# A change to a kernel

A Trainium2 kernel in Tile. Each change is traced through the code before it is run; then its result is given, and at the end why.

## The inputs

From the reference program:

~~~python
D_MODEL = 1024
BATCH = 1
SEQ = 512
DEPTH = 2
N_MIXERS = 2
N_SSD = (DEPTH + 1) // 2
N_GMLP = DEPTH // 2
SSD_EXPAND = 2
SSD_INNER = SSD_EXPAND * D_MODEL
SSD_HEADDIM = 64
SSD_HEADS = SSD_INNER // SSD_HEADDIM
SSD_GROUPS = 8
SSD_STATE = 128
SSD_CONV_DIM = SSD_INNER + 2 * SSD_GROUPS * SSD_STATE
SSD_IN_DIM = 2 * SSD_INNER + 2 * SSD_GROUPS * SSD_STATE + SSD_HEADS
CONV_K = 4
CHUNK = 128
DT_MIN = 0.001
DT_MAX = 0.1
GMLP_INNER = 2 * D_MODEL
GMLP_GROUPS = 16
GMLP_GROUP_DIM = GMLP_INNER // GMLP_GROUPS
GMLP_CHUNK = 128
FFN_DIM = int(math.ceil((8 * D_MODEL / 3) / 256) * 256)
PLE_DIM = 256
RMS_EPS = 1e-6
LN_EPS = 1e-5
kernel_name = 'hybrid_ssd_gmlp_trunk'
_first_inputs = setup_inputs
_narrow_inputs = setup_inputs
~~~

The reference program's inputs, by name, type and shape:

~~~text
x: float32 [1, 512, 1024]
p: float32 [2, 1, 512, 256]
norm_mix: float32 [2, 1024]
norm_ffn: float32 [2, 1024]
ssd_w_in: float32 [1, 1024, 6176]
ssd_conv_w: float32 [1, 4, 4096]
ssd_conv_b: float32 [1, 4096]
ssd_dt_bias: float32 [1, 32]
ssd_a_log: float32 [1, 32]
ssd_d: float32 [1, 32]
ssd_norm_w: float32 [1, 2048]
ssd_w_out: float32 [1, 2048, 1024]
gmlp_w_in: float32 [1, 1024, 4096]
gmlp_b_in: float32 [1, 4096]
gmlp_ln_w: float32 [1, 2048]
gmlp_ln_b: float32 [1, 2048]
gmlp_w_s: float32 [1, 16, 128, 128]
gmlp_b_s: float32 [1, 16, 128]
gmlp_w_out: float32 [1, 2048, 1024]
ffn_w_gate: float32 [2, 1024, 2816]
ffn_w_up: float32 [2, 1024, 2816]
ffn_w_down: float32 [2, 2816, 1024]
ple_w_proj: float32 [2, 256, 1024]
ple_norm: float32 [2, 1024]
ple_gate_norm: float32 [2, 1024]
ple_w_gate: float32 [2, 1024, 1024]
final_norm: float32 [1024]
~~~

## The kernel

This version passes the check below.

~~~python
from contextlib import ExitStack
import concourse.bass as bass
import concourse.tile as tile
from concourse import mybir
from concourse.masks import make_identity
from concourse._compat import with_exitstack
F32 = mybir.dt.float32
F32R = mybir.dt.float32r
AF = mybir.ActivationFunctionType
ALU = mybir.AluOpType
P = 128
S = 512
DM = 1024
KD = DM // P
FF = 2816
NCH = 4
SI = 2048
RMS_EPS = 1e-6
LN_EPS = 1e-5
PRI = 400
def f32(ap):
    return ap.bitcast(F32)
class Weights:
    def __init__(self, tc, raw_pool, hl_pool, ahead=2):
        self.tc, self.nc, self.raw_pool, self.hl_pool, self.ahead = tc, tc.nc, raw_pool, hl_pool, ahead
        self.raws, self.units = [], []
        self.loaded = self.split = self.taken = 0
        self.tiles = {}
    def add(self, dmas, views):
        r = len(self.raws)
        self.raws.append([dmas, None])
        for v in views:
            self.units.append((r, v))
    def _load(self, r):
        while self.loaded <= min(r, len(self.raws) - 1):
            raw = self.raw_pool.tile([P, 2048], F32, tag="wraw", name=f"wraw{self.loaded}")
            for dst, src in self.raws[self.loaded][0]:
                self.nc.sync.dma_start(out=dst(raw), in_=src)
            self.raws[self.loaded][1] = raw
            self.loaded += 1
    def _split(self, i):
        nc = self.nc
        while self.split <= min(i, len(self.units) - 1):
            n = self.split
            r, view = self.units[n]
            self._load(r + 1)
            src = view(self.raws[r][1])
            a, b = src.shape[1], src.shape[2]
            hi = self.hl_pool.tile([P, 1024], F32R, tag="whi", name=f"whi{n}")
            lo = self.hl_pool.tile([P, 1024], F32R, tag="wlo", name=f"wlo{n}")
            hi = hi[:, : a * b].rearrange("p (a b) -> p a b", b=b)
            lo = lo[:, : a * b].rearrange("p (a b) -> p a b", b=b)
            nc.scalar.activation(hi, src, AF.Copy)
            (nc.vector if n > 1 else nc.gpsimd).tensor_tensor(lo, src, f32(hi), op=ALU.subtract)
            self.tiles[n] = (hi, lo)
            self.split += 1
    def get(self, n=1, ahead=None):
        i = self.taken
        with self.tc.high_priority(offset=min(PRI, 50 * i)):
            self._split(i + max(n, self.ahead) if ahead is None else i + n - 1 + ahead)
        self.taken += n
        return [self.tiles.pop(i + j) for j in range(n)]
@with_exitstack
def trunk(ctx: ExitStack, tc: tile.TileContext, x, p, norm_mix, norm_ffn, ssd_w_in, ssd_conv_w,
          ssd_conv_b, ssd_dt_bias, ssd_a_log, ssd_d, ssd_norm_w, ssd_w_out, gmlp_w_in, gmlp_b_in,
          gmlp_ln_w, gmlp_ln_b, gmlp_w_s, gmlp_b_s, gmlp_w_out, ffn_w_gate, ffn_w_up, ffn_w_down,
          ple_w_proj, ple_norm, ple_gate_norm, ple_w_gate, final_norm, out):
    nc = tc.nc
    act = nc.scalar.activation
    tt = nc.vector.tensor_tensor
    stt = nc.vector.scalar_tensor_tensor
    mm = nc.tensor.matmul
    cp = ctx.enter_context(tc.tile_pool(name="cp", bufs=1))
    hp = ctx.enter_context(tc.tile_pool(name="hp", bufs=1))
    raw_pool = ctx.enter_context(tc.tile_pool(name="wr", bufs=2))
    hl_pool = ctx.enter_context(tc.tile_pool(name="wh", bufs=3))
    wk = ctx.enter_context(tc.tile_pool(name="wk", bufs=1))
    psp = ctx.enter_context(tc.tile_pool(name="psp", bufs=8, space=bass.MemoryType.PSUM))
    names = iter(range(10**6))
    BUFS = {"zs": 4, "acc": 2, "xsT": 4, "BT": 1, "CT": 2, "Btok": 1, "xdt": 2, "xdd": 1,
            "prev": 1, "x3": 1, "csb": 2, "lm": 2, "cbm": 1, "yt": 1, "u": 2, "sq": 2, "rs": 2}
    def work(tag, dt=F32):
        return wk.tile([P, S], dt, tag=tag, name=f"{tag}_{next(names)}", bufs=BUFS[tag])
    def slot(tag, dt=F32):
        return hp.tile([P, S], dt, tag=tag, name=f"{tag}_{next(names)}")
    sets = ["x", "g"]
    def xslot(k):
        return slot(f"{sets[0]}h{k}", F32R), slot(f"{sets[0]}l{k}", F32R)
    def gslot(k):
        return slot(f"{sets[1]}h{k}", F32R), slot(f"{sets[1]}l{k}", F32R)
    def bank():
        return psp.tile([P, S], F32, tag="ps", name=f"ps_{next(names)}")
    W = Weights(tc, raw_pool, hl_pool)
    def add_cols(src, col, kb, cols, units=None):
        v = src.rearrange("(k p) n -> p k n", p=P)
        W.add([(lambda t, kb=kb, cols=cols: t[:, : kb * cols].rearrange("p (k n) -> p k n", n=cols),
                v[:, :, col : col + cols])],
              [lambda t, kb=kb, cols=cols, m=m: t[:, : kb * cols].rearrange("p (k n) -> p k n", n=cols)
               [:, :, m * P : (m + 1) * P] for m in range(cols // P)])
    def add_proj(i):
        v = ple_w_proj[i].rearrange("(k p) n -> p k n", p=P)
        W.add([(lambda t: t.rearrange("p (k n) -> p k n", n=DM), v)],
              [lambda t, m=m: t.rearrange("p (k n) -> p k n", n=DM)[:, :, m * S : (m + 1) * S] for m in range(2)])
    def add_rows(src, row, kb):
        v = src[row * P : (row + kb) * P].rearrange("(k p) n -> p k n", p=P)
        W.add([(lambda t: t.rearrange("p (k n) -> p k n", n=DM), v)],
              [lambda t, m=m: t.rearrange("p (k n) -> p k n", n=DM)[:, :, m * S : (m + 1) * S] for m in range(2)])
    def add_halves(src, col, n):
        for j in range(n):
            for h2 in range(2):
                v = src[h2 * S : (h2 + 1) * S, col + j * S : col + (j + 1) * S]
                W.add([(lambda t: t.rearrange("p (k n) -> p k n", n=S), v.rearrange("(k p) n -> p k n", p=P))],
                      [lambda t, m=m: t.rearrange("p (k n) -> p k n", n=S)[:, 2 * m : 2 * m + 2] for m in range(2)])
    w_in0 = ssd_w_in[0]
    w_in0v = w_in0.rearrange("(k p) n -> p k n", p=P)
    def add_ffn(i):
        for part in FFN_PARTS:
            for j in range(part[0], part[1], 2):
                if i and j == 8:
                    add_proj(1)
                add_cols(ffn_w_gate[i], j * P, KD, 256)
                add_cols(ffn_w_up[i], j * P, KD, 256)
            kb = part[1] - part[0]
            for m in range(4):
                add_cols(ffn_w_down[i][part[0] * P : part[1] * P], m * 256, kb, 256)
    FFN_PARTS = ((0, 8), (8, 16), (16, 22))
    def add_dt():
        v128 = lambda t: t[:, :1024].rearrange("p (k n) -> p k n", n=P)
        W.add([(lambda t: v128(t)[:, :, :32], w_in0v[:, :, 6144:6176]),
               (lambda t: v128(t)[:, :, 32:], w_in0v[:, :, 6048:6144])], [v128])
    def add_group(g):
        W.add([(lambda t: t.rearrange("p (k n) -> p k n", n=256)[:, :, :P], w_in0v[:, :, 4096 + g * P : 4096 + (g + 1) * P]),
               (lambda t: t.rearrange("p (k n) -> p k n", n=256)[:, :, P:], w_in0v[:, :, 5120 + g * P : 5120 + (g + 1) * P])],
              [lambda t, m=m: t.rearrange("p (k n) -> p k n", n=256)[:, :, m * P : (m + 1) * P] for m in range(2)])
        if g == 5:
            for m in range(4):
                add_cols(ssd_w_out[0][0:1024], m * 256, 8, 256)
        if g == 0:
            add_dt()
        add_cols(w_in0, 2048 + g * 256, KD, 256)
        add_cols(w_in0, g * 256, KD, 256)
    for g in range(8):
        add_group(g)
    for m in range(4):
        add_cols(ssd_w_out[0][1024:1792], m * 256, 6, 256)
    add_proj(0)
    add_rows(ssd_w_out[0], 14, 2)
    add_ffn(0)
    for m in range(4):
        add_cols(ple_w_gate[0], m * 256, KD, 256)
    add_halves(gmlp_w_in[0], 2048, 4)
    for half in range(2):
        for j in range(4):
            add_cols(gmlp_w_in[0], half * 1024 + j * 256, KD, 256)
        for m in range(4):
            add_cols(gmlp_w_out[0][half * 1024 : (half + 1) * 1024], m * 256, 8, 256)
    add_ffn(1)
    add_halves(ple_w_gate[1], 0, 2)
    ident = cp.tile([P, P], F32, name="ident")
    make_identity(nc, ident)
    ones = cp.tile([P, P], F32, name="ones")
    nc.vector.memset(ones, 1.0)
    ones_r = cp.tile([P, P], F32R, name="ones_r")
    nc.vector.tensor_copy(ones_r, ones)
    U = cp.tile([P, P], F32, name="U")
    nc.gpsimd.memset(U, 1.0)
    nc.gpsimd.affine_select(out=U, in_=U, pattern=[[1, P]], compare_op=ALU.is_ge, fill=0.0, base=0, channel_multiplier=-1)
    Lm = cp.tile([P, P], F32, name="Lm")
    nc.gpsimd.memset(Lm, 1.0)
    nc.gpsimd.affine_select(out=Lm, in_=Lm, pattern=[[-1, P]], compare_op=ALU.is_gt, fill=0.0, base=0, channel_multiplier=1)
    eps6 = cp.tile([P, 1], F32, name="eps6")
    nc.vector.memset(eps6, RMS_EPS)
    eps5 = cp.tile([P, 1], F32, name="eps5")
    nc.vector.memset(eps5, LN_EPS)
    rowN, rowA, rowB, rowC = work("csb")[:, :P], work("Btok")[:, :P], work("cbm")[:, :P], work("prev")[:, :P]
    nc.scalar.dma_start(out=rowN[:16], in_=norm_mix.rearrange("i (b q) -> (i b) q", q=P))
    x_tok = []
    for c in range(NCH):
        a, b = slot(f"gh{2 * c}"), slot(f"gh{2 * c + 1}")
        nc.sync.dma_start(out=a, in_=x[0, c * P : (c + 1) * P, :S])
        nc.sync.dma_start(out=b, in_=x[0, c * P : (c + 1) * P, S:])
        x_tok.append((a, b))
    W._load(0)
    q = nc.sync
    q.dma_start(out=rowA, in_=ssd_conv_w[0].rearrange("j (b q) -> (j b) q", q=P))
    nc.vector.memset(rowB[:32], 0.0)
    for dst, src in (((16, 32), norm_ffn.rearrange("i (b q) -> (i b) q", q=P)),
                     ((32, 64), ssd_conv_b[0].rearrange("(b q) -> b q", q=P)),
                     ((64, 80), ssd_norm_w[0].rearrange("(b q) -> b q", q=P)),
                     ((80, 96), ple_norm.rearrange("i (b q) -> (i b) q", q=P)),
                     ((112, 128), ple_gate_norm.rearrange("i (b q) -> (i b) q", q=P))):
        q.dma_start(out=rowB[dst[0] : dst[1]], in_=src)
    d2 = cp.tile([P, 2], F32, name="d2")
    q.dma_start(out=d2[96:112], in_=ssd_d[0].rearrange("(b h) -> b h", h=2))
    nc.vector.tensor_copy(rowB[96:112].rearrange("b (h e) -> b h e", e=64),
                          d2[96:112].unsqueeze(2).to_broadcast([16, 2, 64]))
    dtb = cp.tile([P, 32], F32, name="dtb")
    q.dma_start(out=dtb, in_=ssd_dt_bias.partition_broadcast(P).rearrange("q o h -> q (o h)"))
    for dst, src in (((0, 8), final_norm.rearrange("(b q) -> b q", q=P)),
                     ((8, 24), gmlp_b_in[0, 0:2048].rearrange("(b q) -> b q", q=P)),
                     ((24, 40), gmlp_ln_w[0].rearrange("(b q) -> b q", q=P)),
                     ((40, 56), gmlp_ln_b[0].rearrange("(b q) -> b q", q=P))):
        q.dma_start(out=rowC[dst[0] : dst[1]], in_=src)
    p_tok = [None, None]
    def load_p(i, t):
        for j in range(2):
            nc.gpsimd.dma_start(
                out=t[j].rearrange("q (c d) -> q c d", d=256),
                in_=p[i, 0, j * 256 : (j + 1) * 256].rearrange("(c q) d -> q c d", q=P))
        p_tok[i] = t
    def tr(ps, src):
        nc.tensor.transpose(ps, src, ident)
    pcols = cp.tile([P, 4, P], F32, name="pcols")
    def mm3(ps, wh, wl, xh, xl, start, stop):
        mm(ps, wh, xh, start=start, stop=False)
        mm(ps, wh, xl, start=False, stop=False)
        mm(ps, wl, xh, start=False, stop=stop)
    def split(src, hi, lo):
        act(hi, src, AF.Copy)
        tt(lo, src, f32(hi), op=ALU.subtract)
    def stat(accum, eps, tag="BT"):
        hi, lo = work(tag, F32R), work("rs", F32R)
        split(accum, hi, lo)
        ps = bank()
        mm(ps, ones_r, lo, start=True, stop=False)
        mm(ps, ones_r, hi, start=False, stop=True)
        rs = work("rs")
        act(rs, ps, AF.Sqrt, bias=eps)
        nc.vector.reciprocal(rs, rs)
        return rs
    def rstd_tok(accum, eps=eps6):
        t = wk.tile([P, NCH, 2], F32, tag="rt", name=f"rt_{next(names)}", bufs=4)
        ps = bank()
        for c in range(NCH):
            mm(ps[:, 2 * c : 2 * c + 2], accum[:, c * P : (c + 1) * P], ones[:, :2], start=True, stop=True)
        flat = t.rearrange("q c o -> q (c o)")
        act(flat, ps[:, : 2 * NCH], AF.Sqrt, bias=eps)
        nc.vector.reciprocal(flat, flat)
        return t
    def on_rows(t, copy=nc.scalar.copy):
        ps = bank()
        for c in range(NCH):
            tr(ps[:, c * P : (c + 1) * P], t[:, c, 0:1].to_broadcast([P, P]))
        rs = work("rs")
        copy(rs, ps)
        return rs
    def embed_p(i, spare):
        for kb in range(2):
            ps = bank()
            for c in range(NCH):
                tr(ps[:, c * P : (c + 1) * P], p_tok[i][c // 2][:, (c % 2) * 256 + kb * P : (c % 2) * 256 + (kb + 1) * P])
            t = work("acc")
            nc.vector.tensor_copy(t, ps)
            split(t, *spare[kb])
    def ple_embed(i, spare):
        (ph, pl) = zip(*spare)
        E, accum = [], None
        for m2 in range(2):
            (wh, wl), = W.get()
            for mi in range(4):
                m = m2 * 4 + mi
                ps = bank()
                for k in range(2):
                    mm3(ps, wh[:, k, mi * P : (mi + 1) * P], wl[:, k, mi * P : (mi + 1) * P], ph[k], pl[k], k == 0, k == 1)
                e = slot(f"e{m}")
                nc.vector.tensor_scalar_mul(e, ps, pcol(80 + i * 8 + m))
                if accum is None:
                    accum = work("yt")
                    act(accum, ps, AF.Square, scale=1.0 / 32)
                else:
                    sq = work("sq")
                    act(sq, ps, AF.Square, scale=1.0 / 32)
                    nc.gpsimd.tensor_tensor(accum, accum, sq, op=ALU.add)
                E.append(e)
        def finish():
            rs = stat(accum, eps6)
            for m in range(8):
                nc.gpsimd.tensor_tensor(E[m], E[m], rs, op=ALU.mult)
            yield
        return E, finish()
    def sq_accum(src, accum, k, scale=1.0 / 32):
        sq = work("sq")
        act(sq, src, AF.Square, scale=scale)
        if accum is None:
            return sq
        nc.gpsimd.tensor_tensor(sq, sq, accum, op=ALU.add)
        return sq
    def pcol(n):
        return pcols[:, 1, n : n + 1]
    def pcolC(n):
        return pcols[:, 2, n : n + 1]
    def pcolN(n):
        return pcols[:, 3, n : n + 1]
    def to_columns(j, rows, n):
        ps = bank()
        nc.tensor.transpose(ps[:, :n], rows[:n], ident[:n, :n])
        nc.vector.tensor_copy(pcols[:, j, :n], ps[:, :n])
    H = [None] * KD
    Xh, Xl = [None] * KD, [None] * KD
    ss = cp.tile([P, NCH], F32, name="ss")
    ss2 = cp.tile([P, NCH, 2], F32, name="ss2")
    rtok = cp.tile([P, NCH, 1], F32, name="rtok")
    to_columns(3, rowN, 16)
    xT = [bank() for _ in range(KD - 1)]
    def tr_x(ps, k, c):
        tr(ps[:, c * P : (c + 1) * P], x_tok[c][k // 4][:, (k % 4) * P : (k % 4 + 1) * P])
    for c in range(NCH):
        one = slice(c, c + 1)
        stt(slot("e6"), x_tok[c][0], 1.0 / DM, x_tok[c][0], op0=ALU.mult, op1=ALU.mult, accum_out=ss2[:, c, 0:1])
        act(slot("e7"), x_tok[c][1], AF.Square, scale=1.0 / 32, accum_out=ss2[:, c, 1:2])
        tt(ss[:, one], ss2[:, c, 0:1], ss2[:, c, 1:2], op=ALU.add)
        act(rtok[:, c], ss[:, one], AF.Sqrt, bias=eps6)
        nc.vector.reciprocal(rtok[:, c], rtok[:, c])
        for k in range(KD - 1):
            tr_x(xT[k], k, c)
    rs = on_rows(rtok, nc.vector.tensor_copy)
    for k in range(KD):
        if k == KD - 1:
            xT.append(bank())
            for c in range(NCH):
                tr_x(xT[k], k, c)
        t = work("acc")
        stt(t, xT[k], pcolN(k), rs, op0=ALU.mult, op1=ALU.mult)
        Xh[k], Xl[k] = xslot(k)
        act(Xh[k], t, AF.Copy)
        (nc.gpsimd if k % 2 else nc.vector).tensor_tensor(Xl[k], t, f32(Xh[k]), op=ALU.subtract)
        H[k] = slot(f"h{k}")
        act(H[k], xT[k], AF.Copy)
    class Norm:
        def __init__(self, col, swap=False):
            self.col, self.accum, self.tok, self.rs = col, None, None, None
            if swap:
                nonlocal Xh, Xl
                Xh, Xl = [None] * KD, [None] * KD
                sets.reverse()
        def block(self, k):
            w = self.col(k)
            Xh[k], Xl[k] = xslot(k)
            act(Xh[k], H[k], AF.Identity, scale=w)
            stt(Xl[k], H[k], w, f32(Xh[k]), op0=ALU.mult, op1=ALU.subtract)
            self.accum = sq_accum(H[k], self.accum, k)
        def rstd(self):
            if self.rs is None:
                self.rs = stat(self.accum, eps6)
            return self.rs
    def gemm(n, KB, hi, lo, evac, outer=0, tick=None, ahead=None):
        m = 0
        while m < n:
            cnt = outer if m == 0 and outer > 1 else 1
            us = W.get(cnt, ahead)
            pss = [bank() for _ in range(cnt)]
            for k in range(KB):
                if tick is not None and k % (KB // 2 // cnt) == 0:
                    tick()
                for (wh, wl), ps in zip(us, pss):
                    mm3(ps, wh[:, k], wl[:, k], hi[k], lo[k], k == 0, k == KB - 1)
            for ps in pss:
                evac(m, ps)
                m += 1
    def conv_silu(b, ps, dst):
        a = work("acc")
        act(a, ps, AF.Identity, scale=pcols[:, 0, 96 + b : 97 + b], bias=pcol(32 + b))
        for j in (2, 1, 0):
            d = 3 - j
            stt(a[:, d:], ps[:, : S - d], pcols[:, 0, j * 32 + b : j * 32 + b + 1], a[:, d:], op0=ALU.mult, op1=ALU.add)
        act(dst, a, AF.Silu)
    GH, GL = [None] * KD, [None] * KD
    grp = {}
    def in_proj(g):
        d = {"xs": [], "zs": []}
        grp[g] = d
        def bc(m, ps):
            t = work("CT" if m else "BT")
            conv_silu((24 if m else 16) + g, ps, t)
            d["C" if m else "B"] = t
        def xs(m, ps):
            t = work("xsT")
            conv_silu(2 * g + m, ps, t)
            d["xs"].append(t)
        def z(m, ps):
            t = work("zs")
            act(t, ps, AF.Silu)
            d["zs"].append(t)
        return bc, xs, z
    def hb(t, g, c0, c1):
        return t[:, c0:c1, 4 * g : 4 * g + 4].unsqueeze(3).to_broadcast([P, c1 - c0, 4, 64])
    def v3(t):
        return t.rearrange("q (h e) -> q h e", e=64)
    def v4(t):
        return t.rearrange("q (c h e) -> q c h e", h=4, e=64)
    def hc(t, g, c, n=64):
        return t[:, c, 4 * g : 4 * g + 4].unsqueeze(2).to_broadcast([P, 4, n])
    def ssd(g):
        d = grp.pop(g)
        BT, CT, xsT, zs = d["B"], d["C"], d["xs"], d["zs"]
        sl = [slice(c * P, (c + 1) * P) for c in range(NCH)]
        segs, csbs = {}, {}
        def load(c):
            csbs[c] = work("csb")
            nc.gpsimd.dma_start(out=csbs[c].rearrange("q (h l) -> q h l", l=P),
                                in_=cs_dram[c, 4 * g : 4 * g + 4].partition_broadcast(P))
        def seg(c):
            csb = csbs.pop(c)
            for hh in range(4):
                o = csb[:, hh * P : (hh + 1) * P]
                nc.vector.tensor_scalar(o, o, cs[:, c, 4 * g + hh : 4 * g + hh + 1], 0.0, op0=ALU.subtract, op1=ALU.min)
            lm = work("lm")
            act(lm, csb, AF.Exp)
            l3 = lm.rearrange("q (h l) -> q h l", l=P)
            tt(l3, l3, cbm[:, sl[c]].unsqueeze(1).to_broadcast([P, 4, P]), op=ALU.mult)
            segs[c] = lm
        def y(c, yt):
            lm = segs.pop(c)
            psy = bank()
            for hh in range(4):
                mm(psy[:, hh * 64 : (hh + 1) * 64], lm[:, hh * P : (hh + 1) * P],
                   xdt[c // 2][:, (c % 2) * 256 + hh * 64 : (c % 2) * 256 + (hh + 1) * 64], start=True, stop=True)
            if c == 0:
                nc.vector.tensor_copy(yt, psy[:, :256])
            else:
                mm(psy[:, 256:], CT[:, sl[c]], prev[c - 1], start=True, stop=True)
                tt(v3(yt), v3(psy[:, 256:]), hc(ecs, g, c), op=ALU.mult)
                tt(yt, yt, psy[:, :256], op=ALU.add)
        us = []
        def tail(c2, yt):
            ps = bank()
            for cc in range(2):
                for b in range(2):
                    tr(ps[:, b * 256 + cc * P : b * 256 + (cc + 1) * P], yt[:, cc * 256 + b * P : cc * 256 + (b + 1) * P])
            for b in range(2):
                if c2 == 0:
                    us.append(work("u"))
                o = us[b][:, c2 * 256 : (c2 + 1) * 256]
                stt(o, xsT[b][:, c2 * 256 : (c2 + 1) * 256], pcol(96 + 2 * g + b), ps[:, b * 256 : (b + 1) * 256],
                    op0=ALU.mult, op1=ALU.add)
                tt(o, o, zs[b][:, c2 * 256 : (c2 + 1) * 256], op=ALU.mult)
        load(0)
        load(1)
        yield 2
        ps = bank()
        for c in range(NCH):
            mm(ps[:, sl[c]], BT[:, sl[c]], CT[:, sl[c]], start=True, stop=True)
        cbm = work("cbm")
        tt(cbm.rearrange("q (c l) -> q c l", l=P), ps.rearrange("q (c l) -> q c l", l=P),
           U.unsqueeze(1).to_broadcast([P, NCH, P]), op=ALU.mult)
        ps = bank()
        for c in range(NCH):
            tr(ps[:, sl[c]], BT[:, sl[c]])
        Btok = work("Btok")
        act(Btok, ps, AF.Copy)
        xdt = []
        for c2 in range(2):
            ps = bank()
            for cc in range(2):
                for b in range(2):
                    tr(ps[:, cc * 256 + b * P : cc * 256 + (b + 1) * P], xsT[b][:, sl[2 * c2 + cc]])
            t = work("xdt")
            tt(v4(t), v4(ps), hb(dt, g, 2 * c2, 2 * c2 + 2), op=ALU.mult)
            xdt.append(t)
        x01, p01, x3 = work("xdd"), work("prev"), work("x3")
        nc.gpsimd.tensor_tensor(v4(x01), v4(xdt[0]), hb(dec, g, 0, 2), op=ALU.mult)
        nc.gpsimd.tensor_tensor(v3(x3[:, :256]), v3(xdt[1][:, :256]), hc(dec, g, 2), op=ALU.mult)
        xdd = [x01[:, :256], x01[:, 256:], x3[:, :256]]
        prev = [p01[:, :256], p01[:, 256:], x3[:, 256:]]
        seg(0)
        load(2)
        seg(1)
        load(3)
        yield 3
        pst = [bank(), bank()]
        for c in range(3):
            mm(pst[c // 2][:, (c % 2) * 256 : (c % 2 + 1) * 256], Btok[:, sl[c]], xdd[c], start=True, stop=True)
        nc.vector.tensor_copy(prev[0], pst[0][:, :256])
        for c in (1, 2):
            nc.gpsimd.tensor_tensor(v3(prev[c]), v3(prev[c - 1]), hc(cd, g, c), op=ALU.mult)
            tt(prev[c], prev[c], pst[c // 2][:, (c % 2) * 256 : (c % 2 + 1) * 256], op=ALU.add)
        yield 1
        yt = work("yt")
        y(0, yt[:, :256])
        seg(2)
        yield 2
        y(1, yt[:, 256:])
        seg(3)
        yield 2
        tail(0, yt)
        yt = work("yt")
        y(2, yt[:, :256])
        yield 2
        y(3, yt[:, 256:])
        yield 2
        tail(1, yt)
        accum = sq_accum(us[1], sq_accum(us[0], None, 0, scale=1.0 / 16), 1, scale=1.0 / 16)
        yield 4
        rs = stat(accum, eps5, "sq")
        for b in range(2):
            k = 2 * (g % 4) + b
            GH[k], GL[k] = gslot(k)
            stt(us[b], us[b], pcol(64 + 2 * g + b), rs, op0=ALU.mult, op1=ALU.mult)
            split(us[b], GH[k], GL[k])
    def add_h(m, ps):
        tt(H[m], H[m], ps, op=ALU.add)
    bc, xs, z = in_proj(0)
    def first_bc(m, ps):
        if m == 0:
            to_columns(0, rowA, P)
            to_columns(1, rowB, P)
            to_columns(2, rowC, 56)
        bc(m, ps)
    gemm(2, KD, Xh, Xl, first_bc, outer=2, ahead=0)
    alog = work("Btok")[:, :32]
    q.dma_start(out=alog, in_=ssd_a_log.partition_broadcast(P).rearrange("q o h -> q (o h)"))
    dtT = work("lm")
    gemm(1, KD, Xh, Xl, lambda m, ps: nc.vector.tensor_copy(dtT[:32], ps[:32]))
    gemm(1, KD, Xh, Xl, xs)
    ps_dt = bank()
    for c in range(NCH):
        nc.tensor.transpose(ps_dt[:, c * 32 : (c + 1) * 32], dtT[:32, c * P : (c + 1) * P], ident[:32, :32])
    def ct(name):
        return cp.tile([P, NCH, 32], F32, name=name)
    tmp = work("xdd").rearrange("q (n c h) -> q n c h", c=NCH, h=32)
    v, e_, s_, s2 = (tmp[:, n] for n in range(4))
    dt, da = ct("dt"), ct("da")
    tt(v, ps_dt[:, :P].rearrange("q (c h) -> q c h", h=32), dtb.unsqueeze(1).to_broadcast([P, NCH, 32]), op=ALU.add)
    act(s_, v, AF.Abs)
    act(e_, s_, AF.Exp, scale=-1.0)
    nc.vector.tensor_scalar_add(s_, e_, 2.0)
    nc.vector.reciprocal(s_, s_)
    tt(s_, s_, e_, op=ALU.mult)
    tt(s2, s_, s_, op=ALU.mult)
    nc.vector.tensor_scalar_mul(dt, s2, 2.0 / 17)
    for n in (15, 13, 11, 9, 7, 5, 3, 1):
        stt(dt, dt, 2.0 / n, s_ if n == 1 else s2, op0=ALU.add, op1=ALU.mult)
    stt(dt, v, 0.0, dt, op0=ALU.max, op1=ALU.add)
    act(alog, alog, AF.Exp)
    stt(da, dt, -1.0, alog.unsqueeze(1).to_broadcast([P, NCH, 32]), op0=ALU.mult, op1=ALU.mult)
    cs, ecs, dec, cd = ct("cs"), ct("ecs"), ct("dec"), ct("cd")
    cs_dram = ctx.enter_context(tc.tile_pool(name="dr", bufs=1, space=bass.MemoryType.DRAM)).tile([NCH, 32, P], F32, name="cs_dram")
    def decays():
        ps = bank()
        flat = [t.rearrange("q c h -> q (c h)") for t in (da, cs, ecs, dec, cd)]
        for j, mat in enumerate((U, Lm, ones)):
            mm(ps[:, j * P : (j + 1) * P], mat, flat[0], start=True, stop=True)
        nc.vector.tensor_copy(flat[1], ps[:, :P])
        for j in range(3):
            act(flat[2 + j], ps[:, j * P : (j + 1) * P], AF.Exp)
    def spread():
        ps = bank()
        for c in range(NCH):
            nc.tensor.transpose(ps[:32, c * P : (c + 1) * P], cs[:, c], ident)
        csT = work("lm")
        nc.vector.tensor_copy(csT[:32], ps[:32])
        nc.sync.dma_start(out=cs_dram.rearrange("c h l -> h c l"), in_=csT[:32].rearrange("h (c l) -> h c l", l=P))
    load_p(0, [slot("e6"), slot("e7")])
    gemm(1, KD, Xh, Xl, lambda m, ps: xs(1, ps))
    gemm(1, KD, Xh, Xl, lambda m, ps: z(0, ps))
    later = [lambda: None, decays]
    gemm(1, KD, Xh, Xl, lambda m, ps: z(1, ps), tick=lambda: later.pop(0)())
    running = []
    def tick():
        for r in list(running):
            r[0] -= 1
            if r[0] == 0:
                r[0] = next(r[1], None)
                if r[0] is None:
                    running.remove(r)
    begin = {0: 14, 1: 12, 7: 6}
    now = [0]
    def tock():
        for g in list(grp):
            if 12 * g + begin.get(g, 8) == now[0]:
                running.append([1, ssd(g)])
        now[0] += 1
        tick()
    now[0] = 12
    for g in range(1, 8):
        bc, xs, z = in_proj(g)
        for b, evac in enumerate((bc, bc, xs, xs, z, z)):
            gemm(1, KD, Xh, Xl, lambda m, ps: evac(b % 2, ps), tick=tock)
            if g == 1 and b == 0:
                spread()
            if g == 5 and b == 1:
                gemm(8, 8, GH, GL, add_h)
    spare = [xslot(k) for k in range(2)]
    embed_p(0, spare)
    gemm(8, 6, GH, GL, add_h, outer=2, tick=tick)
    while running:
        tick()
    E, finish_e = ple_embed(0, spare)
    assert not running
    nf = Norm(lambda k: pcol(16 + k))
    for m2 in range(2):
        (wh, wl), = W.get()
        pss = [bank() for _ in range(4)]
        for mi, ps in enumerate(pss):
            sl = slice(mi * P, (mi + 1) * P)
            for k in range(2):
                mm3(ps, wh[:, k, sl], wl[:, k, sl], GH[6 + k], GL[6 + k], k == 0, k == 1)
        for mi, ps in enumerate(pss):
            add_h(4 * m2 + mi, ps)
            nf.block(4 * m2 + mi)
    def ffn(norm, after, early):
        for pi, (b0, b1) in enumerate(FFN_PARTS):
            for j in range(b0, b1, 2):
                if norm.rs is not None:
                    next(early, None)
                gate = [None, None]
                def on_gate(m, ps):
                    rs = norm.rstd()
                    a = work("acc")
                    tt(a, ps, rs, op=ALU.mult)
                    s = work("zs")
                    act(s, a, AF.Silu)
                    nc.gpsimd.tensor_tensor(s, s, rs, op=ALU.mult)
                    gate[m] = s
                def on_up(m, ps):
                    k = j - b0 + m
                    t = work("xsT")
                    tt(t, ps, gate[m], op=ALU.mult)
                    GH[k], GL[k] = gslot(k)
                    split(t, GH[k], GL[k])
                gemm(2, KD, Xh, Xl, on_gate, outer=2 if j == 0 else 0)
                gemm(2, KD, Xh, Xl, on_up)
            def on_down(m, ps, last=pi == 2):
                add_h(m, ps)
                if last:
                    after(m)
            gemm(8, b1 - b0, GH, GL, on_down, outer=2)
    def ple_gate(norm, xh, xl, E, after):
        def on(m, ps):
            a = work("acc")
            tt(a, ps, norm.rstd(), op=ALU.mult)
            s = work("zs")
            act(s, a, AF.Sigmoid)
            nc.gpsimd.tensor_tensor(s, s, E[m], op=ALU.mult)
            tt(H[m], H[m], s, op=ALU.add)
            after(m)
        gemm(8, KD, xh, xl, on, outer=2)
    npg = Norm(lambda k: pcol(112 + k))
    ws_raw = [work("xdt"), work("xdt"), work("xdd"), work("x3")]
    bsb = [work("prev"), work("CT"), work("lm"), work("lm")]
    wsT = [work("csb"), work("csb"), work("cbm"), work("Btok")]
    binb = []
    for j in range(4):
        nc.gpsimd.dma_start(out=ws_raw[j].rearrange("t (g s) -> t g s", s=P), in_=gmlp_w_s[0, 4 * j : 4 * j + 4].rearrange("g t s -> t g s"))
        nc.gpsimd.dma_start(out=bsb[j].rearrange("q (g t) -> q g t", t=P),
                            in_=gmlp_b_s[0, 4 * j : 4 * j + 4].partition_broadcast(P))
    def spatial():
        next(finish_e)
        yield
        for j in range(4):
            ps = bank()
            for gg in range(4):
                tr(ps[:, gg * P : (gg + 1) * P], ws_raw[j][:, gg * P : (gg + 1) * P])
            tt(wsT[j].rearrange("s (g t) -> s g t", t=P), ps.rearrange("s (g t) -> s g t", t=P),
               U.unsqueeze(1).to_broadcast([P, 4, P]), op=ALU.mult)
        yield
        for j in range(4):
            ps = bank()
            mm(ps, ones, wsT[j], start=True, stop=True)
            for gg in range(4):
                sl = slice(gg * P, (gg + 1) * P)
                stt(bsb[j][:, sl], ps[:, sl], pcolC(40 + 4 * j + gg), bsb[j][:, sl], op0=ALU.mult, op1=ALU.add)
        for j, tag in enumerate(("xdt", "xdt", "xdd", "x3")):
            binb.append(work(tag))
            nc.gpsimd.dma_start(out=binb[j], in_=gmlp_b_in[0, 2048 + j * S : 2048 + (j + 1) * S].partition_broadcast(P))
        yield
    ffn(nf, npg.block, early=spatial())
    xh, xl = Xh, Xl
    nm1 = Norm(lambda k: pcolN(8 + k), swap=True)
    ple_gate(npg, xh, xl, E, nm1.block)
    V = [[None] * 4 for _ in range(NCH)]
    stats = cp.tile([P, NCH, 4, 6], F32, name="stats")
    mv = cp.tile([P, NCH, 2], F32, name="mv")
    for n in range(4):
        pss = [bank() for _ in range(NCH)]
        for kk in range(4):
            (wh, wl), = W.get()
            if n == 0 and kk == 3:
                nm1.tok = rstd_tok(nm1.accum)
            for k2 in range(2):
                k = 2 * kk + k2
                for c in range(NCH):
                    sl = slice(c * P, (c + 1) * P)
                    mm3(pss[c], Xh[k][:, sl], Xl[k][:, sl], wh[:, k2], wl[:, k2], k == 0, k == KD - 1)
        rs = nm1.rstd()
        for c in range(NCH):
            t = work("acc")
            stt(t, pss[c], nm1.tok[:, c, 0:1], binb[n], op0=ALU.mult, op1=ALU.add)
            V[c][n] = slot(f"e{4 * n + c}") if n < 2 else work("zs" if n == 2 else "xsT")
            act(V[c][n], t, AF.Gelu)
            nc.vector.bn_stats(stats[:, c, n], V[c][n])
    for c in range(NCH):
        nc.vector.bn_aggr(mv[:, c], stats[:, c].rearrange("q a b -> q (a b)"))
    sd = cp.tile([P, NCH], F32, name="sd")
    act(sd, mv[:, :, 1], AF.Sqrt, bias=eps5)
    nc.vector.reciprocal(sd, sd)
    for n in range(4):
        for c in range(NCH):
            nc.vector.tensor_scalar(V[c][n], V[c][n], mv[:, c, 0:1], sd[:, c : c + 1], op0=ALU.subtract, op1=ALU.mult)
    nf1 = Norm(lambda k: pcol(24 + k))
    for half in range(2):
        us = []
        def on_u(m, ps):
            a = work("acc")
            tt(a, ps, rs, op=ALU.mult)
            us.append(work("u"))
            act(us[-1], a, AF.Gelu, bias=pcolC(8 + half * 8 + m))
            if m:
                mix(m - 1)
        def mix(m):
            g = half * 8 + m
            j, gg = g // 4, g % 4
            uu = us[m]
            pm = bank()
            for c in range(NCH):
                mm(pm[:, c * P : (c + 1) * P], V[c][j][:, gg * P : (gg + 1) * P], wsT[j][:, gg * P : (gg + 1) * P], start=True, stop=True)
            mx = work("BT" if m % 2 else "CT")
            stt(mx.rearrange("d (c t) -> d c t", t=P), pm.rearrange("d (c t) -> d c t", t=P), pcolC(24 + g),
                bsb[j][:, gg * P : (gg + 1) * P].unsqueeze(1).to_broadcast([P, NCH, P]), op0=ALU.mult, op1=ALU.add)
            nc.gpsimd.tensor_tensor(mx, mx, uu, op=ALU.mult)
            GH[m], GL[m] = gslot(m)
            split(mx, GH[m], GL[m])
        gemm(8, KD, Xh, Xl, on_u)
        mix(7)
        def on_out(m, ps):
            add_h(m, ps)
            if half:
                nf1.block(m)
        gemm(8, 8, GH, GL, on_out, outer=2)
    we = [work("prev"), work("xdd")]
    wf = [work("csb"), work("csb")]
    for nt in range(2):
        nc.gpsimd.dma_start(out=we[nt], in_=ple_norm[1, nt * S : (nt + 1) * S].partition_broadcast(P))
        nc.gpsimd.dma_start(out=wf[nt], in_=final_norm[nt * S : (nt + 1) * S].partition_broadcast(P))
    E = [[slot(f"e{2 * c + nt}") for nt in range(2)] for c in range(NCH)]
    sums = cp.tile([P, 2, NCH, 3], F32, name="sums")
    rte = cp.tile([P, NCH], F32, name="rte")
    rtf = cp.tile([P, NCH], F32, name="rtf")
    def rms_tok(dst, n, c0=0, c1=NCH):
        tt(dst[:, c0:c1], sums[:, n, c0:c1, 0], sums[:, n, c0:c1, 1], op=ALU.add)
        act(dst[:, c0:c1], dst[:, c0:c1], AF.Sqrt, bias=eps6)
        nc.vector.reciprocal(dst[:, c0:c1], dst[:, c0:c1])
    def embed_tok():
        (ph, pl) = zip(*spare)
        for nt in range(2):
            (wh, wl), = W.get()
            for c in range(NCH):
                sl = slice(c * P, (c + 1) * P)
                ps = bank()
                for k in range(2):
                    mm3(ps, ph[k][:, sl], pl[k][:, sl], wh[:, k], wl[:, k], k == 0, k == 1)
                nc.vector.tensor_copy(E[c][nt], ps)
                act(work("sq"), ps, AF.Square, scale=1.0 / 32, accum_out=sums[:, 0, c, nt : nt + 1])
    def embed_finish():
        rms_tok(rte, 0)
        for c in range(NCH):
            for nt in range(2):
                stt(E[c][nt], E[c][nt], rte[:, c : c + 1], we[nt], op0=ALU.mult, op1=ALU.mult)
    npg1 = Norm(lambda k: pcol(120 + k))
    spare = [(work("lm", F32R), work("xdt", F32R)) for _ in range(2)]
    def embed():
        load_p(1, [work("cbm"), work("Btok")])
        yield
        embed_p(1, spare)
        yield
        yield
        embed_tok()
        yield
        embed_finish()
        yield
    ffn(nf1, npg1.block, embed())
    h_tok = [[slot(f"xh{2 * c + nt}") for nt in range(2)] for c in range(NCH)]
    def transpose_h(nt):
        for c in range(NCH):
            ps = bank()
            for kk in range(4):
                tr(ps[:, kk * P : (kk + 1) * P], H[4 * nt + kk][:, c * P : (c + 1) * P])
            act(h_tok[c][nt], ps, AF.Copy)
    def on_gate_tok(c, nt, ps, o, n, last):
        g = work("zs")[:, :n]
        act(g, ps[:, o : o + n], AF.Sigmoid, scale=rtok2[:, c, 0:1])
        if last:
            act(rte[:, :1], g[:, :1], AF.Sqrt)
        ge = work("xsT")[:, :n]
        h = h_tok[c][nt][:, o : o + n]
        tt(ge, g, E[c][nt][:, o : o + n], op=ALU.mult)
        tt(h, h, ge, op=ALU.add)
        dst = sums[:, 1, c, nt : nt + 1]
        if nt and (c == 2 or last):
            stt(work("sq")[:, :n], h, 1.0 / DM, h, op0=ALU.mult, op1=ALU.mult, accum_out=dst)
        else:
            act(work("sq")[:, :n], h, AF.Square, scale=1.0 / 32, accum_out=dst)
        nc.gpsimd.tensor_tensor(h, h, wf[nt][:, o : o + n], op=ALU.mult)
    def norm_out(c0, c1):
        rms_tok(rtf, 1, c0, c1)
        for c in range(c0, c1):
            for n in range(2):
                o = slot(f"xl{2 * c + n}")
                if n and c == 3:
                    act(o, h_tok[c][n], AF.Identity, scale=rtf[:, c : c + 1])
                else:
                    nc.vector.tensor_scalar_mul(o, h_tok[c][n], rtf[:, c : c + 1])
                nc.sync.dma_start(out=out[0, c * P : (c + 1) * P, n * S : (n + 1) * S], in_=o)
    for nt in range(2):
        parts = [(c, 0, S) for c in range(NCH)]
        if nt:
            parts[-1:] = [(NCH - 1, 0, 256), (NCH - 1, 256, 256)]
        pss = [bank() for _ in parts]
        def products(i, kk, wh, wl):
            c, o, n = parts[i]
            sl, cols = slice(c * P, (c + 1) * P), slice(o, o + n)
            for k2 in range(2):
                k = 2 * kk + k2
                mm3(pss[i][:, cols], Xh[k][:, sl], Xl[k][:, sl], wh[:, k2, cols], wl[:, k2, cols], k == 0, k == KD - 1)
        first = 1 if nt else 4
        for kk in range(first):
            (wh, wl), = W.get()
            for i in range(len(parts)):
                products(i, kk, wh, wl)
        if nt == 0:
            rtok2 = rstd_tok(npg1.accum)
            transpose_h(0)
            transpose_h(1)
        us = W.get(4 - first) if nt else []
        for i, (c, o, n) in enumerate(parts):
            for kk, (wh, wl) in enumerate(us, first):
                products(i, kk, wh, wl)
            on_gate_tok(c, nt, pss[i], o, n, o > 0)
            if nt and c == 1:
                norm_out(0, 2)
            if nt and c == 3 and o == 0:
                s3 = sums[:, 1, 3]
                tt(s3[:, 0:1], s3[:, 0:1], s3[:, 1:2], op=ALU.add)
    norm_out(2, 3)
    norm_out(3, 4)
_INS = ['x', 'p', 'norm_mix', 'norm_ffn', 'ssd_w_in', 'ssd_conv_w', 'ssd_conv_b', 'ssd_dt_bias',
        'ssd_a_log', 'ssd_d', 'ssd_norm_w', 'ssd_w_out', 'gmlp_w_in', 'gmlp_b_in', 'gmlp_ln_w',
        'gmlp_ln_b', 'gmlp_w_s', 'gmlp_b_s', 'gmlp_w_out', 'ffn_w_gate', 'ffn_w_up', 'ffn_w_down',
        'ple_w_proj', 'ple_norm', 'ple_gate_norm', 'ple_w_gate', 'final_norm']
_OUTS = [((1, 512, 1024), 'float32')]
def kernel(**inputs):
    import numpy as _np
    import concourse.bacc as _bacc
    import concourse.tile as _tile
    from concourse import mybir as _mybir
    from concourse.bass_utils import run_bass_kernel_spmd as _run
    nc = _bacc.Bacc("TRN2", target_bir_lowering=False, num_devices=1)
    arrays, args = {}, []
    for name in _INS:
        a = _np.ascontiguousarray(inputs[name])
        arrays[f"in_{name}_dram"] = a
        args.append(nc.dram_tensor(f"in_{name}_dram", a.shape, _mybir.dt.from_np(a.dtype), kind="ExternalInput").ap())
    for i, (shape, dtype) in enumerate(_OUTS):
        dt = _mybir.dt.from_np(_np.dtype(dtype))
        args.append(nc.dram_tensor(f"out_{i}_dram", shape, dt, kind="ExternalOutput").ap())
    with _tile.TileContext(nc) as tc:
        trunk(tc, *args)
    r = _run(nc, [arrays], core_ids=[0])
    got = tuple(r.results[0][f"out_{i}_dram"] for i in range(len(_OUTS)))
    return got[0]
~~~

## The check

Each version is built for the chip and then run in the instruction-level simulator with its race detector on. The run must end, and the outputs must be finite and agree with the reference within bounds. A version can fail by a data race, a semaphore race, a deadlock, NaN or inf, wrong values, a read of memory that it has not written, or a refusal by the build. The simulator fills memory that was never written with NaN and refuses most reads of bytes that still belong to an earlier tile. Tile gives a tile its slot at its first write; tiles of one tag take their slots in the order in which the code first writes them, while other ready work may be reordered; a deadlock over slots is found when the kernel is built. The race detector takes semaphore waits and drains, with what follows from them, as order. Queue order serves between TensorE's matmuls and transposes, except in the row-tile case below; on another engine it does not order a compute instruction's write after an earlier compute instruction's read, whatever the distance. It also counts as data races, when nothing orders them, two engines on one PSUM bank and 32-partition quadrant, reads included; two matmuls from different row tiles of one tiling mode into one bank and quadrant; and two Pool instructions in which different Q7 cores both read or both write the same 16 partitions, the cores being counted from each operand's start partition. A wait on an engine's compute instruction covers its earlier compute instructions. Most reads of SBUF or PSUM bytes last written under another tensor's name are refused, padding included.

## Change 1, to the kernel above

~~~diff
--- before.py
+++ after.py
@@ -563,7 +563,7 @@
                 r[0] = next(r[1], None)
                 if r[0] is None:
                     running.remove(r)
-    begin = {0: 14, 1: 12, 7: 6}
+    begin = {0: 16, 1: 10, 7: 6}
     now = [0]
     def tock():
         for g in list(grp):
~~~

### Trace

1. One hunk, one line. `begin = {0: 14, 1: 12, 7: 6}` becomes `{0: 16, 1: 10, 7: 6}`. It moves the start tick of `ssd(0)` and `ssd(1)`, so it alters the code order of their tile writes. Tags touched: csb, lm, cbm, Btok, xdt, xdd, x3, prev, yt, u, sq, rs, the gh and gl tags of `gslot` and the PSUM tag ps (8 banks). No shape, index or operand changes.

2. Tick arithmetic. `now[0] = 12` before `for g in range(1, 8)`. Each `gemm(1, KD, ...)` has KB 8 and cnt 1, so `k % (KB // 2 // cnt) == 0` holds at k = 0 and 4: two ticks. Six gemms give 12 ticks per group. The start is `12 * g + begin`: `ssd(0)` moves from 14 to 16, `ssd(1)` from 24 to 22, `ssd(2)` stays at 32. The gap from 0 to 1 falls from 10 to 6; the gap from 1 to 2 rises from 8 to 10.

3. Are the inputs of `ssd(1)` present at tick 22? That is g = 1, b = 5, k = 0. B, C and both xs were evacuated at b = 0 to 3. `zs` is the list object that `z` later appends to, and only `tail` reads it, at start + 10. This closes.

4. Segments by the yields 2, 3, 1, 2, 2, 2, 2, 4. For `ssd(0)`: loads 16, cbm/xdt/x3 block 18, pst block 21, y(0) 22, y(1) 24, tail(0) and y(2) 26, y(3) 28, tail(1) 30, end 34. For `ssd(1)`: loads 22, xdt/x3 block 24, pst block 27, y(0) 28, y(1) 30. Within one tick the older generator runs first.

5. csb (2 slots): does `load(1)` of `ssd(1)` at 22 lock up? It needs the slot of csb 3 of `ssd(0)`, read by `seg(3)` at 24. `seg(3)` needs y(1) to free an lm slot, and none of that uses the new csb, whose first reader is in the block at 24 after `seg(3)`. Ready work may pass the held load, so this closes.

6. cbm and Btok (1 slot each): the old readers end with `seg(3)` at 24, ahead of the new block, and the pst matmuls at 21. xdd closes the same way. lm for `seg(0)` and `seg(1)` of `ssd(1)` waits on y(2) and y(3) of `ssd(0)`, as does `xdt[1]` on y(3). These are waits on later code; whether they close depends on what y(3) itself needs.

7. x3 (1 slot). `ssd(0)` keeps `prev[2]` in `x3[:, 256:]`, and y(3) reads it through `mm(psy[:, 256:], CT[:, sl[c]], prev[c - 1], ...)` at tick 28. The new x3 is first written at 24 by `nc.gpsimd.tensor_tensor(v3(x3[:, :256]), v3(xdt[1][:, :256]), ...)`. That write must wait for y(3) of `ssd(0)`; its source `xdt[1]` waits for the same matmuls.

8. Who reads the new x3 before tick 28? The pst block of `ssd(1)` at 27: for c = 2, `mm(pst[c // 2]..., Btok[:, sl[c]], xdd[c], ...)` reads `x3[:, :256]`. It is also the first write of `pst[1]`, because c = 0 and 1 go to `pst[0]`. So the first write of `pst[1]` waits for y(3) of `ssd(0)`.

9. Can y(3) go ahead? Its `psy = bank()` is of the same tag ps and is first written at 28, after `pst[1]` at 27. Tiles of one tag are first written in code order, so `psy` may not take its bank until `pst[1]` has been written. The ring is: psy of y(3), `pst[1]` of `ssd(1)`, new x3, release of old x3, y(3). A free bank among the eight does not break it, since order and not space holds `psy`.

10. Does the same ring exist at the old gaps? At 10, y(3) of `ssd(0)` came at 26 and the pst block of `ssd(1)` at 29. At 8 (1 to 2 before), y(3) came at 36 and pst at 37. In both, `psy` precedes `pst[1]`, so new x3 merely waited. Gap 6 reverses them: 27 before 28. The new gap of 10 between 1 and 2 has y(3) at 34 and pst at 37, so it closes.

11. Forecast: the data formulas are untouched, and the waits for csb and lm are harmless alone. The x3 and ps ring holds on every schedule that keeps the tag order, so the build should find a deadlock over slots before anything runs.

Verdict before the run: it deadlocks (chance of passing: 4 in 100).

### Result

The version deadlocked.

~~~text
DeadlockException: Deadlock detected!
Tile xdt_142_944 (needed by I-945, InstTensorTensor from kernel.py::458) is waiting for a slot of tag 'xdt' of pool 'wk' (bufs=2); all of that tag's slots are held by xdt_111_748, xdt_140_937.
Tile lm_148_964 (needed by I-965, InstActivation from kernel.py::408) is waiting for a slot of tag 'lm' of pool 'wk' (bufs=2); all of that tag's slots are held by lm_134_915, lm_146_955.
Tile csb_149_967 (needed by I-968, InstDMACopy from kernel.py::400) is waiting for a slot of tag 'csb' of pool 'wk' (bufs=2); all of that tag's slots are held by csb_130_868, csb_147_958.
Tile wraw11_1192 (needed by I-1193, InstDMACopy from kernel.py::38) is waiting for a slot of tag 'wraw' of pool 'wr' (bufs=2); all of that tag's slots are held by wraw10_1066, wraw9_896.
Tile x3_145_948 (needed by I-1045, InstTensorTensor from kernel.py::475) is waiting for a slot of tag 'x3' of pool 'wk' (bufs=1); all of that tag's slots are held by x3_114_752.
Tile whi18_1127 (needed by I-1129, InstActivation from kernel.py::53) is waiting for a slot of tag 'whi' of pool 'wh' (bufs=3); all of that tag's slots are held by whi15_898, whi16_1000, whi17_1069.
Tile CT_160_1059 (needed by I-1065, InstActivation from kernel.py::366) is waiting for a slot of tag 'CT' of pool 'wk' (bufs=2); all of that tag's slots are held by CT_70_355, CT_96_667.
If the tiles on a line above must be live at the same time, raise bufs= for their tag or give some of them another tag.
  line 856, in kernel: with _tile.TileContext(nc) as tc:
~~~

## Trying a fix

Steps 7 to 9 found the ring: x3_145_948 waits for x3_114_752, and xdt_142_944 for xdt_111_748, both kept by the late y(3). A repair must place y(3) before the next pst block; shortening its preceding yield keeps both new starts.

~~~diff
--- before.py
+++ after.py
@@ -486,7 +486,7 @@
         yt = work("yt")
         y(2, yt[:, :256])
-        yield 2
+        yield 1
         y(3, yt[:, 256:])
-        yield 2
+        yield 3
         tail(1, yt)
         accum = sq_accum(us[1], sq_accum(us[0], None, 0, scale=1.0 / 16), 1, scale=1.0 / 16)
~~~

y(3) of ssd(0) moves to tick 27 and precedes the pst block there, since the older generator runs first; its psy then precedes pst[1]. The tail stays at 30. The one-slot yt of ssd(1) waits from 28 for that tail, and its u tiles wait from 32 for the end at 34; neither wait holds back its release. The hidden risk is another slot ring at the gap of 6. No space is added. Chance of passing: 85 in 100.

The patched version passed the check.

The run confirms that the order ring is gone with the starts 16 and 10 kept; the patched version was not run on a chip. The patch cures the fault for the check. It gives up one tick between y(2) and y(3) in all eight groups, though one pair needed it. "A repair must place y(3) before the next pst block" is too strong: by the code, a PSUM tag of its own for `pst` would also part the two first writes, though `ps` already takes all eight banks and would have to give some up. That was not run.

## Why change 1 failed

The rule comes from the check's text: tiles of one tag are first written in the order of the code. A wait for a slot may therefore rest on later code only if that code needs nothing that the wait holds back. A tile is also held back when it comes, in the order of its own tag, behind a tile whose first write depends on the wait: here `psy` stands behind `pst[1]`, whose first write needs the new x3. The passing kernel met this with starts 14 and 24: y(3) at 26 and the `pst` block at 29.

On a chip. The build stops while the instructions are being ordered, so no program exists and nothing reaches a chip.

The trace in hindsight. Steps 7 to 9 decided it, and the recount agrees: `ssd(0)` reaches y(3) at 16 + 2 + 3 + 1 + 2 + 2 + 2 = 28, and `ssd(1)` reaches `pst` at 22 + 2 + 3 = 27. Step 10's pairs for the kernel before the change, 26 against 29 and 36 against 37, are also right.

Step 6 left `xdt[1]` and lm open; the message lists both as stuck, and `xdt[1]` lies on the ring beside x3. Step 5's close on csb is consistent: csb_130, likely `load(1)` of `ssd(1)`, got its slot.

Step 7 names the write to `x3[:, :256]`; the message names I-1045, likely the later gpsimd write of `prev[2]`. Both need the same slot. No line of the message names a PSUM tile; that order holds `psy` follows from the code and from the patched run, which moves only y(3). Step 11's remark that the csb and lm waits are harmless alone agrees with the patched version, which keeps the starts 16 and 10 and passes.

To carry over. When a change moves the start ticks of interleaved generators that share tags, tabulate each generator's ticks. Then, for each tile whose slot a later tile awaits, look at the tiles that its last reader writes first, in PSUM or SBUF. Each must come, in code order, before any tile of the same tag whose first write needs the awaited slot.
